# Splitting the retention output into hi/lo parts in column halves, earlier in the last head, and reordering the projection quad on PE

A Trainium2 kernel in raw Bass, reviewed for correctness before it was run.

## The reference

~~~python
import math
import jax, jax.numpy as jnp
from jax import lax
import numpy as np
D_MODEL = 1024
BATCH = 1
SEQ = 1024
DEPTH = 1
SSM_WIDTH = 512
SSM_GROUP = 16
SSM_GROUPS = SSM_WIDTH // SSM_GROUP
SSM_STATE = 64
STEP_MIN = 0.001
STEP_MAX = 0.1
RET_HEADS = 4
RET_DK = 128
RET_DV = 256
RET_QK_WIDTH = RET_HEADS * RET_DK
RET_V_WIDTH = RET_HEADS * RET_DV
RET_CHUNK = 128
ROPE_BASE = 10000.0
D_FF = 4 * D_MODEL
EPS = 1e-6
IN_WIDTH = SSM_WIDTH + 2 * RET_QK_WIDTH + 2 * RET_V_WIDTH + 2 * D_MODEL
IN_SPLITS = (
    SSM_WIDTH,
    SSM_WIDTH + RET_QK_WIDTH,
    SSM_WIDTH + 2 * RET_QK_WIDTH,
    SSM_WIDTH + 2 * RET_QK_WIDTH + RET_V_WIDTH,
    SSM_WIDTH + 2 * RET_QK_WIDTH + 2 * RET_V_WIDTH,
    SSM_WIDTH + 2 * RET_QK_WIDTH + 2 * RET_V_WIDTH + D_MODEL,
)
kernel_name = "hybrid_s5_retention_gated_trunk"
def rmsnorm(x, g):
    x32 = x.astype(jnp.float32)
    y = x32 * lax.rsqrt(jnp.mean(x32 * x32, axis=-1, keepdims=True) + EPS)
    return (y * g.astype(jnp.float32)).astype(x.dtype)
def cmul(ar, ai, br, bi):
    return ar * br - ai * bi, ar * bi + ai * br
def s5_branch(u, lam_re, lam_im, b_re, b_im, c_re, c_im, d_skip, log_step, w_glu, b_glu):
    bsz, seq, _ = u.shape
    f32 = jnp.float32
    u32 = u.astype(f32)
    ug = u32.reshape(bsz, seq, SSM_GROUPS, SSM_GROUP)
    lr = lam_re.astype(f32)
    li = lam_im.astype(f32)
    step = jnp.exp(log_step.astype(f32))[:, None]
    mag = jnp.exp(lr * step)
    a_r = mag * jnp.cos(li * step)
    a_i = mag * jnp.sin(li * step)
    nr, ni = a_r - 1.0, a_i
    den = lr * lr + li * li
    kr = (nr * lr + ni * li) / den
    ki = (ni * lr - nr * li) / den
    bb_r, bb_i = cmul(kr[..., None], ki[..., None], b_re.astype(f32), b_im.astype(f32))
    bu_r = jnp.einsum('blgc,gpc->blgp', ug, bb_r)
    bu_i = jnp.einsum('blgc,gpc->blgp', ug, bb_i)
    a_r_seq = jnp.broadcast_to(a_r[None, None], (1, seq, SSM_GROUPS, SSM_STATE))
    a_i_seq = jnp.broadcast_to(a_i[None, None], (1, seq, SSM_GROUPS, SSM_STATE))
    def combine(e1, e2):
        a1r, a1i, b1r, b1i = e1
        a2r, a2i, b2r, b2i = e2
        ar_, ai_ = cmul(a2r, a2i, a1r, a1i)
        br_, bi_ = cmul(a2r, a2i, b1r, b1i)
        return ar_, ai_, br_ + b2r, bi_ + b2i
    _, _, h_r, h_i = lax.associative_scan(combine, (a_r_seq, a_i_seq, bu_r, bu_i), axis=1)
    y = (jnp.einsum('gcp,blgp->blgc', c_re.astype(f32), h_r)
         - jnp.einsum('gcp,blgp->blgc', c_im.astype(f32), h_i))
    y = y.reshape(bsz, seq, SSM_WIDTH) + d_skip.astype(f32) * u32
    y = jax.nn.gelu(y)
    y = y * jax.nn.sigmoid(y @ w_glu.astype(f32) + b_glu.astype(f32))
    return y.astype(u.dtype)
def rotary(t, pos):
    dk = t.shape[-1]
    inv_freq = ROPE_BASE ** (-jnp.arange(0, dk, 2, dtype=jnp.float32) / dk)
    ang = pos[:, None] * inv_freq[None, :]
    cos, sin = jnp.cos(ang), jnp.sin(ang)
    t1, t2 = t[..., : dk // 2], t[..., dk // 2:]
    return jnp.concatenate([t1 * cos - t2 * sin, t1 * sin + t2 * cos], axis=-1)
def retention_branch(q, k, v, g):
    bsz, seq, _ = q.shape
    f32 = jnp.float32
    n_chunks = seq // RET_CHUNK
    pos = jnp.arange(seq, dtype=f32)
    qh = q.astype(f32).reshape(bsz, seq, RET_HEADS, RET_DK).transpose(0, 2, 1, 3)
    kh = k.astype(f32).reshape(bsz, seq, RET_HEADS, RET_DK).transpose(0, 2, 1, 3)
    vh = v.astype(f32).reshape(bsz, seq, RET_HEADS, RET_DV).transpose(0, 2, 1, 3)
    qh = rotary(qh, pos)
    kh = rotary(kh, pos) * (RET_DK ** -0.5)
    qc = qh.reshape(bsz, RET_HEADS, n_chunks, RET_CHUNK, RET_DK)
    kc = kh.reshape(bsz, RET_HEADS, n_chunks, RET_CHUNK, RET_DK)
    vc = vh.reshape(bsz, RET_HEADS, n_chunks, RET_CHUNK, RET_DV)
    log_gamma = jnp.log(1.0 - 2.0 ** (-5.0 - jnp.arange(RET_HEADS, dtype=f32)))
    idx = jnp.arange(RET_CHUNK, dtype=f32)
    rel = idx[:, None] - idx[None, :]
    inner_decay = jnp.where(rel[None] >= 0,
                            jnp.exp(jnp.maximum(rel, 0.0)[None] * log_gamma[:, None, None]),
                            0.0)
    scores = jnp.einsum('bhncd,bhnsd->bhncs', qc, kc) * inner_decay[None, :, None]
    inner = jnp.einsum('bhncs,bhnse->bhnce', scores, vc)
    zeta = jnp.exp((RET_CHUNK - 1.0 - idx)[None, :] * log_gamma[:, None])
    kv = jnp.einsum('bhnsd,hs,bhnse->bhnde', kc, zeta, vc)
    chunk_decay = jnp.exp(RET_CHUNK * log_gamma)[None, :, None, None]
    def step(state, kv_i):
        return chunk_decay * state + kv_i, state
    _, r_prev = lax.scan(step, jnp.zeros((bsz, RET_HEADS, RET_DK, RET_DV), f32),
                         jnp.moveaxis(kv, 2, 0))
    r_prev = jnp.moveaxis(r_prev, 0, 2)
    xi = jnp.exp((idx + 1.0)[None, :] * log_gamma[:, None])
    cross = jnp.einsum('bhncd,hc,bhnde->bhnce', qc, xi, r_prev)
    o = (inner + cross).reshape(bsz, RET_HEADS, seq, RET_DV)
    o = o * lax.rsqrt(jnp.mean(o * o, axis=-1, keepdims=True) + EPS)
    o = o.transpose(0, 2, 1, 3).reshape(bsz, seq, RET_V_WIDTH)
    return (o * jax.nn.silu(g.astype(f32))).astype(q.dtype)
def setup_inputs(seed: int = 0) -> dict:
    key = jax.random.key(seed)
    ks = jax.random.split(key, 24)
    f32 = jnp.float32
    nrm = lambda k, shape, scale: jax.random.normal(k, shape, f32) * scale
    G, P, C = SSM_GROUPS, SSM_STATE, SSM_GROUP
    x = jax.random.normal(ks[0], (BATCH, SEQ, D_MODEL), f32)
    w_in = nrm(ks[1], (DEPTH, D_MODEL, IN_WIDTH), D_MODEL ** -0.5)
    lam_re = -0.5 + nrm(ks[2], (DEPTH, G, P), 0.01)
    lam_im = math.pi * jnp.broadcast_to(jnp.arange(P, dtype=f32), (DEPTH, G, P)) + nrm(ks[3], (DEPTH, G, P), 0.01)
    b_re = nrm(ks[4], (DEPTH, G, P, C), (2.0 * C) ** -0.5)
    b_im = nrm(ks[5], (DEPTH, G, P, C), (2.0 * C) ** -0.5)
    c_re = nrm(ks[6], (DEPTH, G, C, P), (2.0 * P) ** -0.5)
    c_im = nrm(ks[7], (DEPTH, G, C, P), (2.0 * P) ** -0.5)
    d_skip = nrm(ks[8], (DEPTH, SSM_WIDTH), 1.0)
    log_step = jax.random.uniform(ks[9], (DEPTH, G), f32, math.log(STEP_MIN), math.log(STEP_MAX))
    w_glu = nrm(ks[10], (DEPTH, SSM_WIDTH, SSM_WIDTH), SSM_WIDTH ** -0.5)
    b_glu = nrm(ks[11], (DEPTH, SSM_WIDTH), 0.01)
    w_proj_ssm = nrm(ks[12], (DEPTH, SSM_WIDTH, D_MODEL), SSM_WIDTH ** -0.5)
    w_proj_ret = nrm(ks[13], (DEPTH, RET_V_WIDTH, D_MODEL), RET_V_WIDTH ** -0.5)
    w_out = nrm(ks[14], (DEPTH, D_MODEL, D_MODEL), D_MODEL ** -0.5)
    norm_mix = 1.0 + nrm(ks[15], (DEPTH, D_MODEL), 0.02)
    norm_mlp = 1.0 + nrm(ks[16], (DEPTH, D_MODEL), 0.02)
    w_up = nrm(ks[17], (DEPTH, D_MODEL, D_FF), D_MODEL ** -0.5)
    w_down = nrm(ks[18], (DEPTH, D_FF, D_MODEL), D_FF ** -0.5)
    norm_final = 1.0 + nrm(ks[19], (D_MODEL,), 0.02)
    return {"x": x, "w_in": w_in, "lam_re": lam_re, "lam_im": lam_im,
            "b_re": b_re, "b_im": b_im, "c_re": c_re, "c_im": c_im,
            "d_skip": d_skip, "log_step": log_step, "w_glu": w_glu, "b_glu": b_glu,
            "w_proj_ssm": w_proj_ssm, "w_proj_ret": w_proj_ret, "w_out": w_out,
            "norm_mix": norm_mix, "norm_mlp": norm_mlp, "w_up": w_up, "w_down": w_down,
            "norm_final": norm_final}
def reference(x, w_in, lam_re, lam_im, b_re, b_im, c_re, c_im, d_skip, log_step,
              w_glu, b_glu, w_proj_ssm, w_proj_ret, w_out, norm_mix, norm_mlp,
              w_up, w_down, norm_final):
    h = x
    for l in range(DEPTH):
        z = rmsnorm(h, norm_mix[l])
        proj = z @ w_in[l]
        u, q, k, v, g, gate_a, gate_b = jnp.split(proj, IN_SPLITS, axis=-1)
        y_a = s5_branch(u, lam_re[l], lam_im[l], b_re[l], b_im[l], c_re[l], c_im[l],
                        d_skip[l], log_step[l], w_glu[l], b_glu[l])
        y_b = retention_branch(q, k, v, g)
        merged = (jax.nn.sigmoid(gate_a) * (y_a @ w_proj_ssm[l])
                  + jax.nn.sigmoid(gate_b) * (y_b @ w_proj_ret[l]))
        h = h + merged @ w_out[l]
        z = rmsnorm(h, norm_mlp[l])
        h = h + jnp.square(jax.nn.relu(z @ w_up[l])) @ w_down[l]
    return rmsnorm(h, norm_final)
_drawn_inputs = setup_inputs
def setup_inputs(seed=0):
    import zlib
    import numpy as np
    out = dict(_drawn_inputs(seed))
    spreads = {}
    factors = {'lam_re': 64.0,
     'lam_im': 37.744,
     'b_re': 52.496,
     'b_im': 53.168,
     'c_re': 53.048,
     'c_im': 53.04,
     'log_step': 38.336,
     'b_glu': 45.957,
     'norm_mix': 3.938,
     'norm_mlp': 3.286,
     'norm_final': 8.182}
    for name, (base, spread) in spreads.items():
        noise = np.random.default_rng([zlib.crc32(name.encode()), seed]).standard_normal(out[name].shape)
        drawn = base * np.exp(spread * noise) if base else spread * noise
        out[name] = __import__('jax').numpy.asarray(drawn.astype(out[name].dtype))
    for name, factor in factors.items():
        out[name] = (out[name] * factor).astype(out[name].dtype)
    return out
~~~

## The kernel before

This version passed the check below.

Parts that the change does not touch are left out, as marked.

~~~python
from contextlib import ExitStack
import concourse.bass as bass
from concourse import mybir
F32 = mybir.dt.float32
F32R = mybir.dt.float32r
BF16 = mybir.dt.bfloat16
I32 = mybir.dt.int32
ALU = mybir.AluOpType
ACT = mybir.ActivationFunctionType
P = 128
SEQ = 1024
D = 1024
KT = D // P
NCH = SEQ // P
HALF = 512
FF = 4096
FB = 256
N_FB = FF // FB
N_PLAIN = 2
N_WIN = N_FB - N_PLAIN
FT = FB // P
KH = KT // 2
SSM = 512
GROUPS, STATE, CH = 32, 64, 16
T = P // CH
NT = SEQ // T
MT = SSM // P
PAIRS = GROUPS // 2
QP = PAIRS // MT
GB = 2 * QP
HEADS, DK, DV = 4, 128, 256
EPS = 1e-6
GA = MT + 2
COL_Q = SSM
COL_K = COL_Q + HEADS * DK
COL_V = COL_K + HEADS * DK
COL_G = COL_V + HEADS * DV
COL_GATE = COL_G + HEADS * DV
LD_U, LD_GATE, LD_GLU, LD_PA, LD_RET, LD_PB, LD_OUT, LD_MLP = 0, 4, 20, 22, 26, 50, 58, 66
GR_U, GR_GATE, GR_GLU, GR_PA, GR_RET, GR_PB, GR_OUT, GR_MLP = 0, 1, 5, 6, 8, 16, 18, 20
OUT_U, OUT_GATE, OUT_GLU, OUT_PA, OUT_RET, OUT_PB, OUT_OUT, OUT_MLP = 0, 8, 40, 48, 64, 128, 144, 160
PLAIN_OUT = 20
OUT_WIN = OUT_MLP + PLAIN_OUT * N_PLAIN
SP_Z, SP_Y, SP_YA, SP_YB, SP_M, SP_Z2, SP_HID = 0, 16, 20, 28, 36, 52, 68
DOWN_ORDER = (4, 5, 6, 7, 0, 1, 2, 3)
STEPS_FIRST, STEPS_MID, STEPS_LAST = (2, 3, 7), (1, 2, 5), (0, 1, 4)
LN2 = (0.693359375, -2.12194440e-4)
MAGIC = 12582912.0
ROOT_BITS = 1597463007.0 - 2.0 ** 22 - 2.0 ** 30
def parts(value, n):
    import math
    out = []
    for _ in range(n):
        if value == 0.0:
            out.append(0.0)
            continue
        e = math.floor(math.log2(abs(value))) - 10
        q = round(value / 2.0 ** e) * 2.0 ** e
        out.append(q)
        value -= q
    return out
PER_BATCH = 13
PER_HEAD = 10 * NCH
PER_WIN = 11
class Chain:
    def __init__(self, eng, sem):
        self.eng, self.sem, self.n, self.off, self.mark = eng, sem, 0, 0, 0
    def link(self, ins):
        self.n += 1
        ins.then_inc(self.sem, 1)
        self.eng.wait_ge(self.sem, self.off + self.n)
    def enter(self, i, per):
        self.off, self.mark, self.per = i * per, self.n, per
# ... lines 74 to 77 left out
def build(nc, t):
    with ExitStack() as ctx:
        def sb(name, shape, dt=F32, where=ctx):
            return where.enter_context(nc.sbuf_tensor(name, shape, dt))
        def sem(name):
            return ctx.enter_context(nc.semaphore(name))
# ... lines 84 to 115 left out
        ctx.enter_context(nc.sbuf_tensor("region0", [P, 4 * KT * HALF], F32))
        with ExitStack() as r:
            z_hi = sb("z_hi", [P, KT, SEQ], F32R, r)
            z_lo = sb("z_lo", [P, KT, SEQ], F32R, r)
        with ExitStack() as r:
            h_res = sb("h_res", [P, NCH, D], F32, r)
# ... lines 122 to 127 left out
        ctx.enter_context(nc.sbuf_tensor("region1", [P, 2 * KT * SEQ], F32))
# ... lines 129 to 186 left out
        with ExitStack() as r:
# ... lines 188 to 204 left out
            ors = sb("ors", [P, 1], F32, r)
            yb_raw = sb("yb_raw", [P, KT, SEQ], F32, r)
        with ExitStack() as r:
            m_hi = sb("m_hi", [P, KT, SEQ], F32R, r)
# ... lines 209 to 219 left out
                h_junk = sb("h_junk", [P, D], BF16, q)
        acc = ctx.enter_context(nc.psum_tensor("acc", [P, 4, HALF], F32))
        aux = ctx.enter_context(nc.psum_tensor("aux", [P, 4, HALF], F32))
        u_dram = nc.dram_tensor("u_dram", (MT, P, T, NT), F32, kind="Internal").ap()
        y_dram = nc.dram_tensor("y_dram", (MT, P, T, NT), F32, kind="Internal").ap()
        gate_dram = nc.dram_tensor("gate_dram", (2 * KT, P, SEQ), F32, kind="Internal").ap()
        ma_dram = nc.dram_tensor("ma_dram", (KT, P, SEQ), F32, kind="Internal").ap()
        out_rows = t["out"][0].rearrange("(c p) d -> p c d", p=P)
        x_rows = t["x"][0].rearrange("(c p) d -> p c d", p=P)
        const_in = sem("const_in")
        ident_in = sem("ident_in")
        lam_in = sem("lam_in")
        ls_in = sem("ls_in")
        ls_wide = sem("ls_wide")
        prm_turned = sem("prm_turned")
        prm_ready = sem("prm_ready")
        par_in = sem("par_in")
        ret_in = sem("ret_in")
        x_ready = [sem(f"x_ready{i}") for i in range(NCH)]
        raw = [sem(f"raw{i}") for i in range(2)]
        raw_qkv = [sem(f"raw_qkv{i}") for i in range(2)]
        hi_pool = sem("hi_pool")
        w_ready = sem("w_ready")
        out_ready = sem("out_ready")
        out_free = sem("out_free")
        hi_done = sem("hi_done")
        hi_part = sem("hi_part")
        lo_done = sem("lo_done")
        chain_v = sem("chain_v")
        tick_pool = sem("tick_pool")
        tick_act = sem("tick_act")
        ss_done = sem("ss_done")
        x_scaled = sem("x_scaled")
        x_weighted = sem("x_weighted")
        diag_ready = sem("diag_ready")
        z_turned = sem("z_turned")
        u_out = sem("u_out")
        ct_turned = sem("ct_turned")
        ct_ready = sem("ct_ready")
        prep = sem("prep")
        ab_turned = sem("ab_turned")
        ab_ready = sem("ab_ready")
        kern = sem("kern")
        kern_ready = sem("kern_ready")
        toep_in = sem("toep_in")
        u_blk_in = sem("u_blk_in")
        x_state = sem("x_state")
        scanned = sem("scanned")
        y_prod = sem("y_prod")
        y_copied = sem("y_copied")
        y_sent = sem("y_sent")
        y_back = sem("y_back")
        gelu_arg = sem("gelu_arg")
        gelu_sig = sem("gelu_sig")
        y_done = sem("y_done")
# ... lines 275 to 321 left out
        def _(sp):
            def load(n, src, k=2, waits=None):
                s = n % 2 if waits is None else waits[1]
                if waits is not None:
                    sp.wait_ge(w_ready, waits[0])
                elif n >= 2:
                    sp.wait_ge(w_ready, n - 1)
                sp.dma_start(stage[:, s, :].rearrange("p (k c) -> p k c", k=k), src).then_inc(raw[s], 16)
# ... lines 330 to 426 left out
        def _(pool):
# ... lines 428 to 480 left out
            for i in range(4):
                n = LD_PB + i
                cast(raw[n % 2], 16 * (g_slot + i // 2 + 1), n % 2, GR_PB % 2, 2 * i, freed=OUT_PB - 8 if i == 0 else None)
            pool.wait_ge(lo_done, SP_YB + KT)
            for base, gr in ((LD_PB, GR_PB), (LD_OUT, GR_OUT)):
                for j in range(1 if base == LD_PB else 0, 2):
# ... lines 487 to 551 left out
        def _(pe):
# ... lines 553 to 558 left out
            def features(n, slot, units, col, a_hi, a_lo, half, w_wait=None):
                if n >= 4:
                    wait_bank(n)
                for k in range(units):
                    if w_wait is not None and k % 2 == 0:
                        pe.wait_ge(w_ready, w_wait + k // 2)
                    mm = three(acc[:, n % 4, :], w_hi[:, slot, k, col:col + P], w_lo[:, slot, k, col:col + P],
# ... lines 566 to 569 left out
            def quad(n0, slot, units, a_hi, a_lo, half, w_wait, a_wait=None, hooks={}):
                for k in range(units):
                    if k % 2 == 0:
                        pe.wait_ge(w_ready, w_wait + k // 2)
                    if a_wait is not None:
                        pe.wait_ge(lo_done, a_wait + k)
                    for m in range(4):
                        if k == 0 and n0 >= 4:
# ... lines 578 to 585 left out
            def turn_x(c):
# ... lines 587 to 591 left out
                for b in range(2):
                    n = 2 * c + b
                    if n >= 4:
                        pe.wait_ge(lo_done, SP_Z + n - 3)
                    for q in range(4):
                        k = 4 * b + q
# ... lines 598 to 616 left out
            for c in range(1, 4):
                turn_x(c)
            pe.wait_ge(lo_done, SP_Z + 8)
            pe.wait_ge(prm_ready, 1)
            quad(OUT_U, GR_U % 2, KT, z_hi, z_lo, 0, LD_U + 1, hooks={1: (4,), 2: (5,), 4: (6,), 5: (7,)})
            for m in range(MT):
                if m == 0:
                    pe.wait_ge(lo_done, SP_Z + 16)
                features(OUT_U + MT + m, GR_U % 2, KT, m * P, z_hi, z_lo, 1)
                if m == 0:
                    turn_c()
            def batch(b, steps):
                def gate(o):
# ... lines 630 to 635 left out
                    for k in range(KT):
                        if o % 4 == 0 and k % 4 == 0:
                            pe.wait_ge(w_ready, b * 4 + (LD_GATE + o // 4 * 2 + k // 4 + 1))
                        mm = three(acc[:, n % 4, :], wg[0][:, k, cs], wg[1][:, k, cs],
                                   z_hi[:, k, half * HALF:(half + 1) * HALF],
                                   z_lo[:, k, half * HALF:(half + 1) * HALF], k == 0, k == KT - 1)
                    mm.then_inc(out_ready, 1)
                def turn_ab():
                    if steps is not STEPS_FIRST:
                        pe.wait_ge(y_copied, b)
                    pe.wait_ge(prep, b + 1)
# ... lines 647 to 651 left out
                def impulse():
                    for g in range(GB):
                        q, gp = g // 2, g % 2
                        rows = slice(gp * STATE, (gp + 1) * STATE)
                        out = aux[0:CH, 2 + gp, q * P:(q + 1) * P]
                        nc.tensor.matmul(out, abr[rows, q, T - 1, :],
# ... lines 658 to 672 left out
                def outputs():
# ... lines 674 to 679 left out
                    for q in range(QP):
                        for ri, mat in enumerate((car, can)):
                            for gp in range(2):
                                rows = slice(gp * STATE, (gp + 1) * STATE)
                                mm = nc.tensor.matmul(aux[:, 2 + gp, q * P:(q + 1) * P],
                                                      mat[rows, q, 1:T + 1, :].rearrange("p t c -> p (t c)"),
# ... lines 686 to 704 left out
            for j in range(2):
                for half in range(2):
                    for d in range(4):
                        n = OUT_PA + 8 * j + 4 * half + d
                        if j == 0 and d == 0:
                            pe.wait_ge(lo_done, SP_YA + 4 * (half + 1))
                        features(n, (GR_PA + j) % 2, MT, d * P, y_hi, y_lo, half,
                                 w_wait=LD_PA + 2 * j + 1 if half == 0 and d == 0 else None)
            sg, sq = GR_RET % 2, (GR_RET + 1) % 2
            wg_hi = w_hi[:, sg, 0:4, :].rearrange("p u (a c) -> p (u a) c", a=2)
            wg_lo = w_lo[:, sg, 0:4, :].rearrange("p u (a c) -> p (u a) c", a=2)
            def g_part(h, c, k):
                n = OUT_RET + c
                if k == 0:
                    pe.wait_ge(out_free, h * 16 + (n - 3))
                if c == 0 and k % 4 == 0:
                    pe.wait_ge(w_ready, h * 6 + (LD_RET + k // 4 + 1))
                mm = three(acc[:, n % 4, 0:DV], z_hi[:, k, c * P:(c + 1) * P], z_lo[:, k, c * P:(c + 1) * P],
                           wg_hi[:, k, :], wg_lo[:, k, :], k == 0, k == KT - 1)
                if k == KT - 1:
                    mm.then_inc(out_ready, 1)
            def qkv_part(h, c, k):
                n = OUT_RET + NCH + c
                if k == 0:
                    pe.wait_ge(out_free, h * 16 + (n - 3))
                if c == 0 and k % 2 == 0:
                    pe.wait_ge(w_ready, h * 6 + (LD_RET + 2 + k // 2 + 1))
                mm = three(acc[:, n % 4, :], z_hi[:, k, c * P:(c + 1) * P], z_lo[:, k, c * P:(c + 1) * P],
                           w_hi[:, sq, k, :], w_lo[:, sq, k, :], k == 0, k == KT - 1)
                if k == KT - 1:
                    mm.then_inc(out_ready, 1)
            def pb_quad(k):
                slot = GR_PB % 2
                pe.wait_ge(lo_done, SP_YB + k + 1)
                if k % 2 == 0:
                    pe.wait_ge(w_ready, LD_PB + k // 2 + 1)
                for o in range(4):
                    d, half = o // 2, o % 2
                    if k == 0:
                        wait_bank(OUT_PB + o)
                    mm = three(acc[:, (OUT_PB + o) % 4, :], w_hi[:, slot, k, d * P:(d + 1) * P],
                               w_lo[:, slot, k, d * P:(d + 1) * P], z_hi[:, k, half * HALF:(half + 1) * HALF],
                               z_lo[:, k, half * HALF:(half + 1) * HALF], k == 0, k == KT - 1)
                    if k == KT - 1:
                        mm.then_inc(out_ready, 1)
            def head(h, more):
                def cnt(c):
                    return h * 8 + (c + 1)
                def turn_qk(c):
                    pe.wait_ge(rotated, cnt(c))
                    if c >= 2:
                        pe.wait_ge(yb_stored, cnt(c - 2))
                    nc.tensor.transpose(aux[:, 0, 0:P], rot[:, 0, :, :].rearrange("p a b -> p (a b)"), ident[:])
                    nc.tensor.transpose(aux[:, 0, P:2 * P], kvk[:, c % 2, :], ident[:]).then_inc(qk_turned, 1)
                def score(c):
                    pe.wait_ge(qkt_ready, cnt(c))
                    nc.tensor.matmul(aux[:, 1, 0:P], qkt[:, 1, :], qkt[:, 0, :], start=True, stop=True)\
                      .then_inc(scores, 1)
                    if 1 <= c < NCH - 1:
                        pe.wait_ge(state_ready, h * (NCH - 1) + c)
                    if c < NCH - 1:
                        nc.tensor.matmul(aux[:, 3, 0:DV], kvk[:, c % 2, :], vv[:, c % 2, :], start=True, stop=True)
                def attend(c):
                    pe.wait_ge(prob_ready, cnt(c))
                    if c >= 1:
                        pe.wait_ge(yb_ready, cnt(c - 1))
# ... lines 771 to 780 left out
                for s in range(NCH + 3):
                    for k in range(KT):
                        if s < NCH:
                            qkv_part(h, s, k)
                        elif more:
                            for i in (2 * k, 2 * k + 1):
                                c = 2 * (s - NCH) + i // KT
                                g_part(h + 1, c, i % KT)
                        elif k in (2, 5, 7) and s < NCH + 2:
                            if 3 * (s - NCH) + k // 3 == 5:
                                turn_yb(NCH - 1)
                            pb_quad(3 * (s - NCH) + k // 3)
                        if k == 0 and s >= 3 and (more or s < NCH + 2):
                            turn_yb(s - 3)
                        if k == 1 and 2 <= s <= NCH + 1:
# ... lines 796 to 798 left out
                        if k == 6 and 1 <= s <= NCH:
                            score(s - 1)
                if more:
                    for c in (6, 7):
                        for k in range(KT):
# ... lines 804 to 813 left out
            for j in range(2):
                for d in range(4):
                    for half in range(2):
# ... lines 817 to 821 left out
                        for k in range(KT):
                            if d == 0 and half == 0 and k % 2 == 0:
                                pe.wait_ge(w_ready, LD_PB + 4 * j + k // 2 + 1)
                            mm = three(acc[:, n % 4, :], w_hi[:, slot, k, d * P:(d + 1) * P],
                                       w_lo[:, slot, k, d * P:(d + 1) * P], z_hi[:, k, half * HALF:(half + 1) * HALF],
                                       z_lo[:, k, half * HALF:(half + 1) * HALF], k == 0, k == KT - 1)
                        mm.then_inc(out_ready, 1)
            def turn_z2(c):
                pe.wait_ge(z2_scaled, c + 1)
                for b in range(2):
                    n = 2 * c + b
                    if n >= 4:
                        pe.wait_ge(lo_done, SP_Z2 + n - 3)
                    for q in range(4):
                        k = 4 * b + q
# ... lines 837 to 839 left out
            for j in range(2):
                for c in range(NCH):
# ... lines 842 to 844 left out
                    for k in range(KT):
                        if n == OUT_OUT:
                            pe.wait_ge(lo_done, SP_M + 2 * k + 2)
                        if c == 0 and k % 2 == 0:
                            pe.wait_ge(w_ready, LD_OUT + 4 * j + k // 2 + 1)
# ... lines 850 to 854 left out
            def down_tile(n0, i, p, c, j, h0, waits):
                pe.wait_ge(out_free, n0 + (i - 3))
                if j == 0 and p % 4 == 0:
                    pe.wait_ge(lo_done, h0 + 2 + p // 2)
                if p == 0:
                    pe.wait_ge(*waits[j])
# ... lines 861 to 873 left out
            def plain_block(f):
                n0 = OUT_MLP + PLAIN_OUT * f
                if f == 0:
                    pe.wait_ge(lo_done, SP_Z2 + 8)
                for half in range(2):
                    for q in range(FT):
# ... lines 880 to 882 left out
                        if f == 0 and half == 1 and q == 0:
                            pe.wait_ge(lo_done, SP_Z2 + 16)
                        pe.wait_ge(out_free, n - 3)
                        for k in range(KT):
# ... lines 887 to 925 left out
        def _(act):
            def hi_split(dst, src):
                nc.scalar.activation(dst, src, ACT.Copy).then_inc(hi_done, 1)
            def square_x(c):
                act.wait_ge(x_ready[c], 16)
# ... lines 931 to 945 left out
            nc.scalar.activation(skip_glu[:], acc[:, 3, 2 * PAIRS:40].rearrange("p (i m) -> p i m", i=2), ACT.Copy)
            nc.scalar.activation(coef[:, 2, :], acc[:, 3, 40:40 + PAIRS], ACT.Copy).then_inc(prm_ready, 1)
            hi_z(1)
            square_x(4)
# ... lines 950 to 981 left out
            def batch(b, steps):
# ... lines 983 to 1000 left out
                for o in range(8):
                    gate(o)
                    if o == steps[0]:
# ... lines 1004 to 1007 left out
                        nc.scalar.activation(toep[0:CH, :, :].rearrange("p (b g) s -> p b (g s)", b=2),
                                             aux[0:CH, 2:4, :], ACT.Copy).then_inc(kern_ready, 1)
                        act.wait_ge(kern_ready, b + 1)
                        for j in range(1, T):
                            act.dma_start(toep[j * CH:(j + 1) * CH, :, j * CH:P], toep[0:CH, :, 0:P - j * CH])\
                               .then_inc(toep_in, 16)
                        if steps is not STEPS_FIRST:
                            gelu_sigmoid(b - 1)
                    if o == steps[2]:
# ... lines 1017 to 1022 left out
                        act.dma_start(y_ch[:],
                                      y_dram[bass.ds(b, 1)].rearrange("a p j n -> (a p) (j n)")).then_inc(y_back, 16)
                        if steps is not STEPS_LAST:
                            load_u(b + 1)
            def gelu_sigmoid(b):
# ... lines 1028 to 1066 left out
            for n, (j, half, d) in enumerate(order):
# ... lines 1068 to 1071 left out
                if n >= 2 and n - 2 + GA < len(order):
                    act.wait_ge(ma_sent[(n - 2 + MT) % GA], 16 * ((n - 2) // GA + 1))
                    load_ga(n - 2 + GA)
            act.wait_ge(lo_done, SP_YA + 8)
            act.wait_ge(ret_in, 48)
            def g_sigmoid(h, c):
# ... lines 1078 to 1081 left out
            def head(h, more):
                def cnt(c):
                    return h * 8 + (c + 1)
                def take_qkv(c):
                    n = OUT_RET + NCH + c
                    act.wait_ge(out_ready, h * 16 + (n + 1))
                    act.sem_inc(tick_act, 1)
                    nc.scalar.activation(qk[:, c % 2, 0, :], acc[:, n % 4, 0:DK], ACT.Copy,
                                         scale=gam[:, bass.ds(h, 1)])
                    nc.scalar.activation(qk[:, c % 2, 1, :], acc[:, n % 4, DK:2 * DK], ACT.Copy,
                                         scale=gam[:, bass.ds(h + HEADS, 1)])
                    nc.scalar.activation(vv[:, c % 2, :], acc[:, n % 4, 2 * DK:], ACT.Copy).then_inc(out_free, 1)
                def take_yb(c):
                    act.wait_ge(yb_turned, cnt(c))
                    act.sem_inc(tick_act, 1)
                    nc.scalar.activation(yb_raw[:, bass.ds(h * 2, 2), c * P:(c + 1) * P],
                                         aux[:, 0, 0:2 * P].rearrange("p (e s) -> p e s", e=2), ACT.Copy)\
                      .then_inc(yb_stored, 1)
                def square_o(c):
                    act.wait_ge(o_ready, cnt(c))
                    nc.scalar.activation(o_junk[:], aux[:, 2, 0:DV], ACT.Square, accum_out=oss[:, c % 2:c % 2 + 1])\
                      .then_inc(o_ss, 1)
                def take_qkt(c):
                    act.wait_ge(qk_turned, cnt(c))
                    nc.scalar.activation(qkt[:].rearrange("p a s -> p (a s)"), aux[:, 0, 0:2 * P], ACT.Copy)\
                      .then_inc(qkt_ready, 1)
                def hi_yb(k, cols=slice(0, SEQ)):
                    dst, src = z_hi[:, k, cols], yb_raw[:, k, cols]
                    if cols.stop < SEQ:
                        nc.scalar.activation(dst, src, ACT.Copy).then_inc(hi_part, 1)
                    else:
                        hi_split(dst, src)
                act.wait_ge(out_free, h * 16 + (OUT_RET + NCH))
                for s in range(1, NCH + 4):
                    if s <= NCH:
                        take_qkv(s - 1)
                    if s == NCH and not more:
                        act.wait_ge(out_ready, OUT_PB)
                        hi_yb(0)
                    if s >= 3 and s - 3 < NCH:
                        take_yb(s - 3)
                    if 2 <= s <= NCH + 1:
                        square_o(s - 2)
                    if more and s >= NCH and s < NCH + 3:
                        g_sigmoid(h + 1, 2 * (s - NCH))
                    if s == NCH and not more:
                        hi_yb(1)
                    if s <= NCH:
                        take_qkt(s - 1)
                    if s >= NCH and not more:
                        if s == NCH:
                            for k in range(2, KT - 2):
                                hi_yb(k)
                        elif s == NCH + 1:
                            act.wait_ge(yb_stored, NCH * HEADS - 1)
                            for k in (KT - 2, KT - 1):
                                hi_yb(k, slice(0, SEQ - P))
                        elif s == NCH + 2:
                            act.wait_ge(yb_stored, NCH * HEADS)
                            for k in (KT - 2, KT - 1):
                                hi_yb(k, slice(SEQ - P, SEQ))
                    if more and s >= NCH:
                        for c in ((2 * (s - NCH) + 1,) if s < NCH + 3 else (6, 7)):
                            g_sigmoid(h + 1, c)
            for c in range(NCH):
                g_sigmoid(0, c)
            for i in range(GA):
                act.wait_ge(ma_sent[i], 16 * len([n for n in range(len(order)) if (n + MT) % GA == i]))
            def block_of(n):
                return n // 2, n % 2
            def load_gb(n):
                d, half = block_of(n)
                act.dma_start(gb_t[:, n % 2, :], gate_dram[KT + d, :, half * HALF:(half + 1) * HALF])\
                   .then_inc(gb_in[n % 2], 16)
            def load_ma(n):
                d, half = block_of(n)
                act.dma_start(ma_t[:], ma_dram[d, :, half * HALF:(half + 1) * HALF]).then_inc(ma_in, 16)
            load_gb(0)
            load_gb(1)
            load_ma(0)
# ... lines 1162 to 1164 left out
            for n in range(16):
# ... lines 1166 to 1170 left out
                if n + 2 < 16:
                    act.wait_ge(lo_done, SP_M + n + 1)
                    load_gb(n + 2)
            act.wait_ge(out_ready, OUT_OUT)
            act.wait_ge(lo_done, SP_M + 16)
            for c in range(NCH):
                act.dma_start(h_res[:, c, :], x_rows[:, c, :]).then_inc(xr_in[c], 16)
# ... lines 1178 to 1198 left out
            def s_hi(n, dst, src):
                act.wait_ge(s_raw, n)
                nc.scalar.activation(dst, src, ACT.Copy).then_inc(s_cast, 1)
            def plain_block(f):
                n0 = OUT_MLP + PLAIN_OUT * f
                act.wait_ge(out_free, n0)
                for n in range(4):
                    act.wait_ge(out_ready, n0 + n + 1)
                    act.wait_ge(lo_done, SP_HID + 4 * f + n - 1)
                    nc.scalar.activation(relu[:, n % 2, :], acc[:, n % 4, :], ACT.Relu).then_inc(out_free, 1)
                    hidden_hi(4 * f + n, relu[:, n % 2, :], n % FT, n // FT)
            def second_hi(i, dst):
                act.wait_ge(raw[i % 2], 16 * (LD_RET // 2 + HEADS + (LD_MLP - LD_PB) // 2 + 2 + i // 2 + 1))
                nc.scalar.activation(dst, stage[:, i % 2, :], ACT.Copy).then_inc(second_cast, 1)
            plain_block(0)
            for i in range(2):
# ... lines 1215 to 1224 left out
            for u in range(2):
                nc.scalar.activation(m_hi[:, 2 * u:2 * u + 2, HALF:SEQ], s1_sum[:, 2 * u:2 * u + 2, :], ACT.Copy)\
                  .then_inc(s_cast, 1)
            for u in range(2):
                act.wait_ge(s_done, 5 + u)
                nc.scalar.activation(s4_hi[:, 2 * u:2 * u + 2, :], s4_sum[:, 2 * u:2 * u + 2, :], ACT.Copy)\
                  .then_inc(s_cast, 1)
            def win_block(g, last=False):
                h0 = g * 4 + 4 * N_PLAIN
                act.wait_ge(prod, g * 7 + 1)
                act.wait_ge(lo_done, h0 + SP_HID)
                nc.scalar.activation(tmp[:, 0, :], aux[:, 0, :], ACT.Copy).then_inc(p1_in, 1)
                act.wait_ge(out_ready, g * 16 + OUT_WIN)
                dw_hi_part(g, 0)
# ... lines 1239 to 1279 left out
        def _(dve):
            ch = Chain(dve, chain_v)
            link = ch.link
            V = nc.vector
            def lo_split(dst, src, hi):
                V.tensor_tensor(dst, src, hi.bitcast(F32), ALU.subtract).then_inc(lo_done, 1)
            def weight_lo(n, slot, u0, done):
                dve.wait_ge(hi_pool, done)
# ... lines 1288 to 1583 left out
            def phases():
# ... lines 1585 to 1587 left out
                while n < NT:
# ... lines 1589 to 1592 left out
                    for p0 in range(0, PAIRS, step_of):
                        ps = slice(p0, p0 + step_of)
                        src = turn[:, :, ps, 0:n]
                        t1, t2 = [a[:, 0:2 * step_of * n].rearrange("p (r q n) -> p r q n", r=2, n=n) for a in (ta, tb)]
# ... lines 1597 to 1632 left out
            for half in range(2):
                hs = slice(half * HALF, (half + 1) * HALF)
                for m in range(MT):
                    n = half * MT + m
# ... lines 1637 to 1639 left out
                for m in range(MT):
                    n = half * MT + m
                    dve.wait_ge(hi_done, SP_YA + n + 1)
                    lo_split(y_lo[:, m, hs], y_raw[:, m, hs], y_hi[:, m, hs])
            for n in range(16):
                i = (n + MT) % GA
# ... lines 1646 to 1656 left out
            def head(h, more):
# ... lines 1658 to 1664 left out
                    V.tensor_tensor(rc[:].rearrange("p a b d -> p (a b) d"), src, cos, ALU.mult)
                    link(V.tensor_tensor(rsn[:].rearrange("p a b d -> p (a b) d"), src, sin, ALU.mult))
                    for a, dst in ((0, rot[:, 0, :, :]),
                                   (1, kvk[:, c % 2, :].rearrange("p (b d) -> p b d", b=2))):
                        V.tensor_tensor(dst[:, 0, :], rc[:, a, 0, :], rsn[:, a, 1, :], ALU.subtract)
                        ins = V.tensor_tensor(dst[:, 1, :], rsn[:, a, 0, :], rc[:, a, 1, :], ALU.add)
                    ins.then_inc(rotated, 1)
                def decay(c):
                    dve.wait_ge(scores, cnt(c))
                    V.tensor_tensor(prob[:], aux[:, 1, 0:P], mask[:, bass.ds(h, 1), :].rearrange("p a s -> p (a s)"),
                                    ALU.mult).then_inc(prob_ready, 1)
                def norm_o(c):
                    dve.wait_ge(o_ready, cnt(c))
                    if c == NCH - 1:
                        pass
                    elif c == 0:
                        V.tensor_copy(state[:], aux[:, 3, 0:DV]).then_inc(state_ready, 1)
                    else:
                        V.scalar_tensor_tensor(out=state[:], in0=state[:], scalar=gam[:, bass.ds(h + 2 * HEADS, 1)],
                                               in1=aux[:, 3, 0:DV], op0=ALU.mult, op1=ALU.add).then_inc(state_ready, 1)
                    dve.wait_ge(o_ss, cnt(c))
                    rstd(ors[:, 0:1], oss[:, c % 2:c % 2 + 1], DV)
                    V.scalar_tensor_tensor(out=yb[:], in0=aux[:, 2, 0:DV], scalar=ors[:, 0:1], in1=silu_g[:, c, :],
                                           op0=ALU.mult, op1=ALU.mult).then_inc(yb_ready, 1)
                    dve.wait_ge(yb_ready, cnt(c))
                def lo_yb(k):
                    dve.wait_ge(hi_done, SP_YB + k + 1)
                    lo_split(z_lo[:, k, :], yb_raw[:, k, :], z_hi[:, k, :])
                for s in range(1, NCH + 2):
                    if s <= NCH:
                        rotate(s - 1)
                    if s == NCH and not more:
                        lo_yb(0)
                    if s >= 2:
                        norm_o(s - 2)
                    if more and s >= NCH:
                        g_silu(h + 1, 2 * (s - NCH))
                    if s == NCH and not more:
                        lo_yb(1)
                        lo_yb(2)
                    if s <= NCH:
                        decay(s - 1)
                    if s in (2, 3) or (s in (4, 5) and not more):
                        next_lo(h, s - 2)
                    if more and s >= NCH:
                        g_silu(h + 1, 2 * (s - NCH) + 1)
                        qkv_lo(h + 1, 2 * (s - NCH))
                        qkv_lo(h + 1, 2 * (s - NCH) + 1)
                    if s == NCH and not more:
                        for k in range(3, KT - 2):
                            lo_yb(k)
                if more:
                    for c in range(4, NCH):
                        g_silu(h + 1, c)
                else:
                    for i, k in enumerate((KT - 2, KT - 1)):
                        cols = slice(0, SEQ - P)
                        dve.wait_ge(hi_part, i + 1)
                        V.tensor_tensor(z_lo[:, k, cols], yb_raw[:, k, cols], z_hi[:, k, cols].bitcast(F32),
                                        ALU.subtract)
                    for k in (KT - 2, KT - 1):
                        cols = slice(SEQ - P, SEQ)
                        dve.wait_ge(hi_done, SP_YB + k + 1)
                        lo_split(z_lo[:, k, cols], yb_raw[:, k, cols], z_hi[:, k, cols])
            def qkv_lo(h, i):
                n = LD_RET + 2 + i
                weight_lo(n, (GR_RET + 1) % 2, 2 * i, h * 6 + (n + 1))
            def next_lo(h, i):
                n = LD_RET + 6 + i
                weight_lo(n, GR_RET % 2, 2 * i, h * 6 + (n + 1))
            for c in range(NCH):
                g_silu(0, c)
# ... lines 1737 to 1744 left out
            for n in range(16):
                d, half = n // 2, n % 2
                hs = slice(half * HALF, (half + 1) * HALF)
                dve.wait_ge(out_ready, OUT_PB + n + 1)
                dve.wait_ge(gb_in[n % 2], 16 * (n // 2 + 1))
# ... lines 1750 to 1753 left out
                dve.wait_ge(hi_done, SP_M + n + 1)
                lo_split(m_lo[:, d, hs], gb_t[:, n % 2, :], m_hi[:, d, hs])
            def add_h(n, c, j):
                dve.wait_ge(out_ready, n + 1)
                hs = slice(j * HALF, (j + 1) * HALF)
                return V.tensor_tensor(h_res[:, c, hs], h_res[:, c, hs], acc[:, n % 4, :], ALU.add)
            for c in range(NCH):
# ... lines 1761 to 1768 left out
            def lo_z2(c):
                for b in range(2):
                    n = 2 * c + b
                    dve.wait_ge(hi_done, SP_Z2 + n + 1)
                    lo_split(m_lo[:, 4 * b:4 * b + 4, c * P:(c + 1) * P],
                             aux[:, n % 4, :].rearrange("p (k s) -> p k s", k=4),
                             m_hi[:, 4 * b:4 * b + 4, c * P:(c + 1) * P])
# ... lines 1776 to 1954 left out
_INS = ["x", "w_in", "lam_re", "lam_im", "b_re", "b_im", "c_re", "c_im", "d_skip", "log_step", "w_glu", "b_glu",
# ... lines 1956 to 1968 left out
def kernel(**inputs):
# ... lines 1970 to 1975 left out
    t = {name: nc.dram_tensor("in_" + name, a.shape, mybir.dt.from_np(a.dtype), kind="ExternalInput").ap()
         for name, a in arrays.items()}
    t["out"] = nc.dram_tensor("out", (1, SEQ, D), F32, kind="ExternalOutput").ap()
# ... lines 1979 to 1981 left out
~~~

## The change

In the last retention head, the hi/lo split of the retention output used to start only after all eight q/k/v chunks were done, so the first projection matmuls waited for it. The change splits columns 0 to 511 of feature tiles 0 to 4 during steps 5, 6 and 7, when the q/k/v matmuls no longer read that half of `z_hi` and `z_lo`. Two new semaphores, `yb_hi` and `yb_lo`, carry the early halves from ACT to DVE and from DVE to PE. `pb_quad` then runs both half-0 outputs before the half-1 outputs, so PE can begin while the second halves are still being split.

~~~diff
--- before.py
+++ after.py
@@ -42,8 +42,10 @@
 PLAIN_OUT = 20
 OUT_WIN = OUT_MLP + PLAIN_OUT * N_PLAIN
 SP_Z, SP_Y, SP_YA, SP_YB, SP_M, SP_Z2, SP_HID = 0, 16, 20, 28, 36, 52, 68
 DOWN_ORDER = (4, 5, 6, 7, 0, 1, 2, 3)
+EARLY_YB = {5: (0,), 6: (1, 2), 7: (3, 4)}
+N_EARLY = 5
 STEPS_FIRST, STEPS_MID, STEPS_LAST = (2, 3, 7), (1, 2, 5), (0, 1, 4)
 LN2 = (0.693359375, -2.12194440e-4)
 MAGIC = 12582912.0
 ROOT_BITS = 1597463007.0 - 2.0 ** 22 - 2.0 ** 30
@@ -243,8 +245,10 @@
         out_ready = sem("out_ready")
         out_free = sem("out_free")
         hi_done = sem("hi_done")
         hi_part = sem("hi_part")
+        yb_hi = sem("yb_hi")
+        yb_lo = sem("yb_lo")
         lo_done = sem("lo_done")
         chain_v = sem("chain_v")
         tick_pool = sem("tick_pool")
         tick_act = sem("tick_act")
@@ -734,13 +738,18 @@
                 if k == KT - 1:
                     mm.then_inc(out_ready, 1)
             def pb_quad(k):
                 slot = GR_PB % 2
-                pe.wait_ge(lo_done, SP_YB + k + 1)
+                if k < N_EARLY:
+                    pe.wait_ge(yb_lo, k + 1)
+                else:
+                    pe.wait_ge(lo_done, SP_YB + k + 1)
                 if k % 2 == 0:
                     pe.wait_ge(w_ready, LD_PB + k // 2 + 1)
-                for o in range(4):
+                for o in (0, 2, 1, 3):
                     d, half = o // 2, o % 2
+                    if k < N_EARLY and o == 1:
+                        pe.wait_ge(lo_done, SP_YB + k + 1)
                     if k == 0:
                         wait_bank(OUT_PB + o)
                     mm = three(acc[:, (OUT_PB + o) % 4, :], w_hi[:, slot, k, d * P:(d + 1) * P],
                                w_lo[:, slot, k, d * P:(d + 1) * P], z_hi[:, k, half * HALF:(half + 1) * HALF],
@@ -1106,9 +1115,11 @@
                     nc.scalar.activation(qkt[:].rearrange("p a s -> p (a s)"), aux[:, 0, 0:2 * P], ACT.Copy)\
                       .then_inc(qkt_ready, 1)
                 def hi_yb(k, cols=slice(0, SEQ)):
                     dst, src = z_hi[:, k, cols], yb_raw[:, k, cols]
-                    if cols.stop < SEQ:
+                    if cols.stop == HALF:
+                        nc.scalar.activation(dst, src, ACT.Copy).then_inc(yb_hi, 1)
+                    elif cols.stop < SEQ:
                         nc.scalar.activation(dst, src, ACT.Copy).then_inc(hi_part, 1)
                     else:
                         hi_split(dst, src)
                 act.wait_ge(out_free, h * 16 + (OUT_RET + NCH))
@@ -1116,23 +1127,26 @@
                     if s <= NCH:
                         take_qkv(s - 1)
                     if s == NCH and not more:
                         act.wait_ge(out_ready, OUT_PB)
-                        hi_yb(0)
+                        hi_yb(0, slice(HALF, SEQ))
                     if s >= 3 and s - 3 < NCH:
                         take_yb(s - 3)
                     if 2 <= s <= NCH + 1:
                         square_o(s - 2)
                     if more and s >= NCH and s < NCH + 3:
                         g_sigmoid(h + 1, 2 * (s - NCH))
                     if s == NCH and not more:
-                        hi_yb(1)
+                        hi_yb(1, slice(HALF, SEQ))
                     if s <= NCH:
                         take_qkt(s - 1)
+                    if not more:
+                        for k in EARLY_YB.get(s, ()):
+                            hi_yb(k, slice(0, HALF))
                     if s >= NCH and not more:
                         if s == NCH:
                             for k in range(2, KT - 2):
-                                hi_yb(k)
+                                hi_yb(k, slice(HALF if k < N_EARLY else 0, SEQ))
                         elif s == NCH + 1:
                             act.wait_ge(yb_stored, NCH * HEADS - 1)
                             for k in (KT - 2, KT - 1):
                                 hi_yb(k, slice(0, SEQ - P))
@@ -1688,9 +1702,15 @@
                                            op0=ALU.mult, op1=ALU.mult).then_inc(yb_ready, 1)
                     dve.wait_ge(yb_ready, cnt(c))
                 def lo_yb(k):
                     dve.wait_ge(hi_done, SP_YB + k + 1)
-                    lo_split(z_lo[:, k, :], yb_raw[:, k, :], z_hi[:, k, :])
+                    cols = slice(HALF if k < N_EARLY else 0, SEQ)
+                    lo_split(z_lo[:, k, cols], yb_raw[:, k, cols], z_hi[:, k, cols])
+                def lo_early(k):
+                    dve.wait_ge(yb_hi, k + 1)
+                    cols = slice(0, HALF)
+                    V.tensor_tensor(z_lo[:, k, cols], yb_raw[:, k, cols], z_hi[:, k, cols].bitcast(F32),
+                                    ALU.subtract).then_inc(yb_lo, 1)
                 for s in range(1, NCH + 2):
                     if s <= NCH:
                         rotate(s - 1)
                     if s == NCH and not more:
@@ -1705,8 +1725,11 @@
                     if s <= NCH:
                         decay(s - 1)
                     if s in (2, 3) or (s in (4, 5) and not more):
                         next_lo(h, s - 2)
+                    if not more:
+                        for k in EARLY_YB.get(s, ()):
+                            lo_early(k)
                     if more and s >= NCH:
                         g_silu(h + 1, 2 * (s - NCH) + 1)
                         qkv_lo(h + 1, 2 * (s - NCH))
                         qkv_lo(h + 1, 2 * (s - NCH) + 1)
~~~

## The check

The check is the build for the chip, then a run in the instruction-level simulator with its race detector on. The run must end, and the outputs must be finite and agree with the reference within bounds. The ways it can end:

A. it passes
B. a data race: two accesses to the same memory (SBUF, PSUM or DRAM) that nothing orders, a PSUM bank conflict among them
C. a semaphore race: a wait that different increments can meet, or an increment or clear that is not ordered with a wait and can change what the wait sees
D. deadlock or hang: instructions wait on each other for ever, whether the build finds the cycle, the simulator stops, or the run times out
E. NaN or inf turns up in an output or on the way
F. wrong values: finite, but they differ from the reference by more than the check allows
G. a read of memory that was never written or still holds another tile's data, or an access out of bounds
H. the build refuses the kernel: no space, an operand or instruction that the hardware rules do not allow, or a check of the builder such as low-precision accumulation
I. the chip stops the program with an error

## The review, before the run

**Early overwrite of `z_hi`/`z_lo`.** The new ACT writes touch columns 0 to 511. The q/k/v matmuls read these columns only for chunks 0 to 3.
- At `s = 5` ACT has run `take_qkv(4)`, which waits until chunk 4's matmul has signalled `out_ready`, so chunks 0 to 3 are finished.
- The last head has no `g_part`. Chunks 4 to 7 read columns 512 and up. Safe.
- DVE's `z_lo` writes inherit this order through `dve.wait_ge(yb_hi, k + 1)`.

**Source data.** Tiles 0 to 4 of `yb_raw` belong to heads 0 to 2, complete at `yb_stored` = 24. At `s = 5` `take_qkt(4)` follows PE's `turn_qk(4)`, which waited for `cnt(2)` = 27. Safe.

**Counts.**
- `yb_hi` and `yb_lo` each get five increments, in order k = 0 to 4, against waits of `k + 1`.
- Only slices that stop at 512 take the `yb_hi` branch. `slice(HALF, SEQ)` still takes `hi_split`, so `hi_done` and `lo_done` keep one increment per tile.
- `hi_part` still gets two increments. Tile 5 is still split whole.

**Deadlock.** `lo_early(0)` needs ACT past `take_qkt(4)`, which needs `rotate(4)`, and that comes earlier on DVE. `pb_quad(0)` waits for `lo_yb(0)`, which follows only `rotate(7)`. `pb_quad(1)` waits for `lo_yb(1)`, behind `norm_o(6)`, just as before the change. No cycle found.

**Banks at k = 0.** `wait_bank(OUT_PB + o)` is still called with each output's own number. Asking for bank 2 before bank 1 only demands a later `out_free`, and `take_qkv(7)` delivers it without PE's help. Accumulations in four different banks do not disturb each other's written-bits.

**Completion order at k = 7: the least trusted place.** The loop is now `for o in (0, 2, 1, 3):` for every k. The signal `mm.then_inc(out_ready, 1)` is still issued inside it at `k == KT - 1`. `out_ready` is a plain count, and `OUT_PB` is 128:
- 129 after o = 0, bank 0
- 130 after o = 2, bank 2
- 131 after o = 1, bank 1
- 132 after o = 3, bank 3

The DVE merge loop was not changed. It goes through `n` in natural order, with `d, half = n // 2, n % 2` and `dve.wait_ge(out_ready, OUT_PB + n + 1)`. Its source lines are not shown, but PE's numbering and `add_h` both use `acc[:, n % 4, :]`.
- n = 0 waits for 129 and reads bank 0. Correct.
- n = 1 waits for 130 and reads bank 1. The value 130 proves only that banks 0 and 2 are done. PE may not have started, or may still be running, the three k = 7 matmuls into bank 1.
- n = 2 waits for 131 and reads bank 2. Safe.
- n = 3 waits for 132. Safe.

No other visible edge closes the gap for n = 1. `gb_in`, `hi_done` and the `ma_dram` loads come from ACT and DMA, and PE gives DVE no signal between 130 and 131. DVE's work on n = 0 may take long enough for PE to finish in practice, but elapsed time is not an order. Without that luck the read sees a sum lacking tile 7. The Trainium skill's page "PSUM — Partial Sum Buffer" says a TensorE write and a VectorE read of one bank and quadrant at the same time is a collision, and that such accesses need a semaphore guard per bank.

This is not a semaphore race: all these increments come from PE in one fixed order, so each wait is met by one definite increment. It is simply the wrong one for bank 1. A detector that follows semaphore order should report PE's write of `acc` bank 1 against DVE's read.

**Other checks.** Dtypes and the `bitcast(F32)` subtraction match the existing partial-column path. The numerics of the split are unchanged. Two more semaphores should fit.

A 6%, B 84%, C 3%, D 2%, E 0.5%, F 3%, G 0.5%, H 0.5%, I 0.5%

Forecast: B.

## The result

The version failed with a data race.

~~~text
PsumBankConflict: PSUM bank conflict (core 0): DVE READ(acc) and the earlier PE WRITE(acc) both use PSUM bank 1, partitions 0-31, and nothing orders them: the earlier instruction is PE instruction #3455 and engine DVE is only synchronized with PE instructions through #3452. Two engines may not access one 2048-byte PSUM bank within the same 32-partition quadrant at the same time, reads included and whether or not their bytes overlap (here partitions 0-127 on PE and 0-127 on DVE): the bank is one single-ported RAM per partition and the hardware does not arbitrate. On trn2 the NEFF runs to completion and NRT reports TRAINIUM_NC_ERROR_TYPE_PSUM_COLLISION (NRT_EXEC_COMPLETED_WITH_ERR, code 1004), a colliding read can return corrupted data and a colliding Activation or DVE write is mostly dropped; measured for every pairing of a PE write, an Activation read or write and a DVE read or write in one block, clean across quadrants and across banks. Order the two with a semaphore wait, or put them on different banks. (neuron-cc's scheduler fences such pairs, in a pass concourse does not run; Tile serializes the accesses to each PSUM bank.)
Prior Instruction I-3475 :  PE Matmult out=[dt.float32@acc_set+512:[[2048, 128], [1, 512]]] in=[dt.float32r@z_hi_set+7680:[[8192, 128], [1, 512]], dt.float32r@w_lo_set+3584:[[8192, 128], [1, 128]]] start_tensor_calc=False stop_tensor_calc=True tile_size=(128, 128) tile_position=(0, 0)  update:S[out_ready]++1
Current Instruction I-8445 : DVE TensorTensor wait:S[gb_in1]>=16 out=[dt.float32@gb_t_set+512:[[1024, 128], [1, 512]]] in=[dt.float32@acc_set+512:[[2048, 128], [1, 512]], dt.float32@gb_t_set+512:[[1024, 128], [1, 512]]] op=AluOpType.mult  update:S[out_free]++1
~~~

## The repair

A later version passed the same check. Against the failing version:

~~~diff
--- before.py
+++ after.py
@@ -739,19 +739,19 @@
                     mm.then_inc(out_ready, 1)
             def pb_quad(k):
                 slot = GR_PB % 2
                 if k < N_EARLY:
                     pe.wait_ge(yb_lo, k + 1)
                 else:
                     pe.wait_ge(lo_done, SP_YB + k + 1)
                 if k % 2 == 0:
                     pe.wait_ge(w_ready, LD_PB + k // 2 + 1)
-                for o in (0, 2, 1, 3):
+                for o in (0, 2, 1, 3) if k < N_EARLY else range(4):
                     d, half = o // 2, o % 2
                     if k < N_EARLY and o == 1:
                         pe.wait_ge(lo_done, SP_YB + k + 1)
                     if k == 0:
                         wait_bank(OUT_PB + o)
                     mm = three(acc[:, (OUT_PB + o) % 4, :], w_hi[:, slot, k, d * P:(d + 1) * P],
                                w_lo[:, slot, k, d * P:(d + 1) * P], z_hi[:, k, half * HALF:(half + 1) * HALF],
                                z_lo[:, k, half * HALF:(half + 1) * HALF], k == 0, k == KT - 1)
                     if k == KT - 1:
~~~

## Why

The fault lies between two lines of `pb_quad` and one wait on DVE. The change made the output loop `for o in (0, 2, 1, 3):` for every k. At `k == KT - 1` that same loop issues `mm.then_inc(out_ready, 1)`. The order in which outputs finish is therefore also the order in which the count rises. DVE's merge loop, which the change did not touch, still takes `n` in natural order behind `dve.wait_ge(out_ready, OUT_PB + n + 1)`.

`OUT_PB` is 128, so the four signals at k = 7 are:
- 129 after o = 0, bank 0
- 130 after o = 2, bank 2
- 131 after o = 1, bank 1
- 132 after o = 3, bank 3

DVE at n = 1 waits for 130 and then reads bank 1. The value 130 shows that o = 0 and o = 2 are done and says nothing of o = 1. The other outputs come out right: n = 0 gets 129, n = 2 gets 131 and n = 3 gets 132.

The message fits this place in each number read below.
- **The PE write.** It goes to `acc_set+512`, which is bank 1. It reads `z_hi_set+7680`, which is 7 * 1024 + 512, so k = 7 and half 1. It reads `w_lo_set+3584`, which is 7 * 512, so slot 0 and d = 0. That is o = 1, and `S[out_ready]++1` marks the last matmul of its group.
- **The DVE read.** It takes `acc_set+512` and `gb_t_set+512` behind `S[gb_in1]>=16`. That is n = 1, since `gb_in[n % 2]` and `16 * (n // 2 + 1)` give semaphore 1 and value 16.
- **The gap.** DVE is synchronized through PE #3452 and the conflict is #3455. The difference of three fits one `three(...)` call: #3452 would end o = 2, and #3453 to #3455 would be o = 1. No PE wait is coded between them at k = 7.

The repair changes one line: `for o in (0, 2, 1, 3) if k < N_EARLY else range(4):`. For k = 5, 6 and 7 the outputs run 0, 1, 2, 3 again. At k = 7 the values 129 to 132 then belong to banks 0 to 3, so each DVE wait covers its own bank. This is a cure: the read of bank 1 now follows the increment on the last matmul into bank 1.

For k below 5 the permuted order stays. No `out_ready` is signalled there, and each bank still receives its tiles in order of k. The order of k = 5 and k = 6 does not bear on the fault either. Restoring natural order at k = 7 alone should be enough (not run).

The diff leaves the early column halves, `yb_hi`, `yb_lo`, `EARLY_YB` and the split waits in `pb_quad` as they were, and the later version passed. Those parts did not cause the failure.

The evidence does not settle whether the two accesses would overlap in time. DVE handles n = 0 first, including a wait on `hi_done`, and that may outlast the six matmuls that PE still has to run for o = 2 and o = 1 after the count of 129. The check objected to the missing order, and no output values are shown. The bodies of `three` and `wait_bank` are left out, so the reading of #3452 rests on the name and the difference of three.

## On a chip

It could do harm on a chip if DVE reached n = 1 early enough: the page on PSUM states that a TensorE write and a VectorE access on one bank and quadrant at once raise `PSUM_COLLISION` and give colliding reads wrong data. By the code, a read that came before those matmuls would take a sum without tile 7's share. Whether the timing on a chip would ever bring the two together is not shown.

## The review in hindsight

The review found the fault and chose the right letter. The deciding step was to write out the count after each output, "130 after o = 2, bank 2", and set it against the unchanged consumer: "n = 1 waits for 130 and reads bank 1." It then declined to accept DVE's work on n = 0 as an order, which is what the message confirms. It also separated this from a semaphore race correctly, since all four increments come from PE in one fixed order.

One small slip lies elsewhere. The review says of bank 2 that "`take_qkv(7)` delivers it". In the last head, chunk 7 is output 48 + 64 + 8 + 7 = 127, which is bank 3; bank 2 is freed by chunk 6, output 126. The conclusion that no further PE work is needed for either release is unaffected.

## What to carry to other kernels

When a producer's loop order is permuted, check whether the iteration that signals is inside that loop. A counting semaphore tells how many items are done, not which, so a consumer that waits for `base + n + 1` relies on the producer finishing in order of n. Write the count after each item beside the bank that the consumer reads at that count. For PSUM, each pair of accesses by different engines to one bank and quadrant must be ordered by semaphores, and elapsed time does not replace that order.
